# A change to a kernel

A Trainium2 kernel in raw Bass. Each change is traced through the code before it is run; then its result is given, and at the end why.

## The inputs

From the reference program:

~~~python
D_MODEL = 2048
BATCH = 1
SEQ = 128
DEPTH = 1
DEC_BATCH = 1
DEC_SEQ = 512
PAST_LEN = 128
GRID_W = 64
N_MOD = 6
EPS = 1e-6
GLA_HEADS = 4
GLA_DK = D_MODEL // 16
GLA_DV = D_MODEL // 8
GLA_KW = GLA_HEADS * GLA_DK
GLA_VW = GLA_HEADS * GLA_DV
GLA_RANK = 16
GLA_TAU = 16.0
GLA_CHUNK = 64
SWA_HEADS = 16
SWA_KV_HEADS = 4
SWA_GROUP = SWA_HEADS // SWA_KV_HEADS
SWA_HEAD_DIM = 64
SWA_QW = SWA_HEADS * SWA_HEAD_DIM
SWA_KVW = SWA_KV_HEADS * SWA_HEAD_DIM
WINDOW = 128
SWA_BLOCK = 128
ROPE_BASE = 10000.0
N_EXPERTS = 16
EXPERT_FF = D_MODEL // 2
CAPACITY_FACTOR = 2
IN_WIDTHS = (GLA_KW, GLA_KW, GLA_VW, GLA_VW, GLA_RANK, GLA_RANK, SWA_QW, SWA_KVW, SWA_KVW, D_MODEL, D_MODEL)
IN_DIM = 2 * GLA_KW + 2 * GLA_VW + 2 * GLA_RANK + SWA_QW + 2 * SWA_KVW + 2 * D_MODEL
kernel_name = 'hybrid_gla_swa_ec_diffusion_step'
~~~

The reference program's inputs, by name, type and shape:

~~~text
x_prompt: float32 [1, 128, 2048]
x_sample: float32 [1, 512, 2048]
state_gla_fwd: float32 [1, 1, 4, 128, 256]
state_gla_bwd: float32 [1, 1, 4, 128, 256]
cache_k: float32 [1, 1, 128, 4, 64]
cache_v: float32 [1, 1, 128, 4, 64]
c: float32 [1, 2048]
c_ctx: float32 [2048]
w_mod: float32 [1, 2048, 12288]
b_mod: float32 [1, 12288]
g_norm1: float32 [1, 2048]
w_in: float32 [1, 2048, 8736]
w_dec_f: float32 [1, 16, 512]
b_dec_f: float32 [1, 512]
w_dec_b: float32 [1, 16, 512]
b_dec_b: float32 [1, 512]
g_gla: float32 [1, 1024]
attn_sink: float32 [1, 16]
w_branch_a: float32 [1, 1024, 2048]
w_branch_b: float32 [1, 1024, 2048]
w_out: float32 [1, 2048, 2048]
g_norm2: float32 [1, 2048]
w_router: float32 [1, 2048, 16]
w_exp_gate: float32 [1, 16, 2048, 1024]
w_exp_up: float32 [1, 16, 2048, 1024]
w_exp_down: float32 [1, 16, 1024, 2048]
g_final: float32 [2048]
~~~

## The kernel

This version passes the check below. Parts that the changes do not touch are left out, as marked.

~~~python
from contextlib import ExitStack
import numpy as np
import concourse.bass as bass
from concourse import mybir
F32 = mybir.dt.float32
F32R = mybir.dt.float32r
I32 = mybir.dt.int32
U32 = mybir.dt.uint32
ALU = mybir.AluOpType
ACT = mybir.ActivationFunctionType
AX = mybir.AxisListType
ds = bass.ds
P = 128
D = 2048
KT = D // P
LAT, CTX = 512, 128
TOK = LAT + CTX
NT = TOK // P
EPS = 1e-6
BANK = 512
GH, GK, GV, RANK = 4, 128, 256, 16
# ... lines 22 to 27 left out
NE, FF = 16, 1024
FT = FF // P
CAP_L = 2 * LAT // NE
CAP_C = 2 * CTX // NE
CAP = CAP_L + CAP_C
COL_GV = 2 * GH * GK
COL_GR = COL_GV + GH * GV
COL_GA = COL_GR + GH * GV
COL_SQ = COL_GA + 2 * RANK
COL_SKV = COL_SQ + SH * HD
COL_GATE_A = COL_SKV + 2 * SKV * HD
COL_GATE_B = COL_GATE_A + D
GA_TILES = 3
SLOTS = 4
SLOT = 2048
# ... lines 43 to 59 left out
    return 2 * m + 1
EXP_G = 3 * 8
X1_BANKS = (5, 6, 7, 2, 3, 4)
# ... lines 63 to 69 stand in the diff
GRANULES_BY = (2, 4, 4, 4)
DVE_SQUARES = (2, 4)
SP = 4
AHEAD = 3
P_A = 0
P_GATE = P_A + 9 * KT
P_OUT = P_GATE + 4 * 48
MOD_ROWS = [[r for r in range(48) if 3 + 24 * (r // 24) + r % 24 * 21 // 24 == k] for k in range(48)]
GATE_PIECES = ((0, KT), (KT, 8), (KT + 8, KT), (2 * KT + 8, 8))
P_EXP = P_OUT + 4 * KT
# ... lines 80 to 88 left out
    same = i[:, None] // CH == i[None, :] // CH
# ... lines 90 to 92 left out
    before = np.where(i[None, :] >= i[:, None], 0.0, -1e30)
    after = np.where(i[None, :] <= i[:, None], 0.0, -1e30)
# ... lines 95 to 108 left out
U_PLACE = [(5, 0, 3, 0), (6, 0, 4, 0), (5, 1, 3, 0), (6, 1, 4, 0), (5, 0, 7, 3), (6, 0, 8, 4), (5, 1, 7, 3),
# ... lines 110 to 113 left out
        self.eng, self.sem, self.base, self.n = eng, sem, 0, 0
    def step(self, ins):
        ins.then_inc(self.sem, 1)
        self.n += 1
        self.eng.wait_ge(self.sem, self.base + self.n)
# ... lines 119 to 121 left out
        self.per = per
# ... lines 123 to 126 left out
def build(nc, T):
# ... lines 128 to 132 left out
    w_eg = T["w_exp_gate"][0].rearrange("e (g p k) n -> e g p k n", p=P, k=2)
    w_eu = T["w_exp_up"][0].rearrange("e (g p k) n -> e g p k n", p=P, k=2)
    w_ed = T["w_exp_down"][0].rearrange("e (k p) n -> e p k n", p=P)
# ... lines 136 to 143 left out
    def row_bcast(row, n=P):
        return row.partition_broadcast(n)
    with ExitStack() as ctx:
        def sb(name, shape, dt=F32):
            return ctx.enter_context(nc.sbuf_tensor(name, shape, dt))
        def sem(name):
            return ctx.enter_context(nc.semaphore(name))
        ps = ctx.enter_context(nc.psum_tensor("ps", [P, 8, BANK], F32))
        cst = sb("cst", [P, C_END])
        ring = sb("ring", [P, SLOTS, SLOT])
        hT = sb("hT", [P, KT, TOK])
        ar_at = nc.sbuf_base
        ar = sb("ar", [P, 30288])
        modc = sb("modc", [P, BANK])
        cond32 = sb("cond32", [P, KT, 32])
        stat = sb("stat", [P, 2 * NT])
        decay = sb("decay", [P, 4, NCH])
        rs_gla = sb("rs_gla", [P, NT * GH])
        sink = sb("sink", [P, SH])
# ... lines 163 to 169 stand in the diff
        part = decay
        fixT = soft[:, 0, 0:2, :].rearrange("p a b -> p (a b)").rearrange("p (b c) -> p b c", c=2)
        ident = cst[:, C_ID:C_ID + P]
        def area(at, *dims):
            n = int(np.prod(dims))
            v = ar[:, at:at + n]
            if len(dims) == 2:
                v = v.rearrange("p (a b) -> p a b", a=dims[0])
            if len(dims) == 3:
                v = v.rearrange("p (a b c) -> p a b c", a=dims[0], b=dims[1])
            return v
        def split_area(name, at, *dims):
            return nc.alloc_sbuf_tensor_at(name, [P, *dims], F32R, offset=ar_at + 4 * at)
        def hT_area(at, n):
            return hT[:, :, :].rearrange("p k t -> p (k t)")[:, at:at + n]
        modrow = area(29264, 2, BANK)
        junk, junk2 = area(8 * D, D), area(10752, D)
# ... lines 187 to 241 left out
        gt2 = area(28240, D)
# ... lines 243 to 249 left out
        tkT = area(27488, 2, ROWS)
        tkD = area(27584, 2, 16)
        tkI = area(27616, 16)
        aff_sums = area(27632, NT, 16)
        flip = cst[0:CAP_L, C_FLIP:C_FLIP + CAP_L]
# ... lines 255 to 279 stand in the diff
        mr_a, mr_d, s_mT, mb_ld, rows_ld, h_m = (
            sem("mod_rows_by_act"), sem("mod_rows_by_dve"),
            sem("mod_rows_transposed_then_summed"), sem("mod_bias"), sem("rows_loaded"), sem("h_modulated"))
# ... lines 283 to 310 left out
        n2_sq, n2_h, n2_tr, n2_cp, n2_st, lg_pe = (sem("x1_squares_summed_then_rooted"), sem("xs_normed"), sem("x1_transposed"),
                                                   sem("x1T_copied"), sem("x1_scaled_stored"), sem("logits_by_chunk"))
        af_e, af_r, af_tr, af_cp, tk_d, tk_tr, tk_cp = (sem("aff_exp"), sem("aff_rows"), sem("aff_transposed"),
                                                        sem("aff_copied"), sem("topk"), sem("topk_transposed"), sem("topk_ready"))
        gi_cp, xs_ld, xs_tr = sem("gather_index"), sem("xs_then_last_rows_gathered"), sem("xs_transposed")
        hd_s, hd_r, hd_tr, hd_cp, ye_r, ye_st = (
            sem("gate_silu"), sem("hidden_then_last_rows_summed"), sem("hidden_transposed"), sem("hidden_copied_then_last_squares_summed"),
            sem("expert_out"), sem("expert_added"))
        y_ld, y_sq, y_r = [sem(f"states_then_y_loaded{t}") for t in range(NT)], sem("y_rooted"), sem("y_ready")
# ... lines 320 to 324 left out
        def gate_split(sp, n, q, lo, hi):
            first = GATE_PIECES[q][0]
            def mod_sums(k):
                dve = sp.eng
                for r in MOD_ROWS[first + k]:
                    m, kk = r // 4, r % 4
# ... lines 331 to 390 left out
        def copy_pT(act, u):
            for i, _ in enumerate(unit_keys(units[u][0])[1]):
# ... lines 393 to 396 left out
                act.activation(pT_of(u, i), ps[:, turned_bank(n), :], ACT.Copy).then_inc(pt_cp, 1)
        def copy_o(act, u):
            t, g = units[u]
            act.wait_ge(pv_pe, u + 1)
            act.activation(swT[:, 2 * g:2 * g + 2, t * P:(t + 1) * P],
# ... lines 402 to 410 stand in the diff
            else:
                eng.wait_ge(piece_used, last + (SP + 1))
        class Split:
            def __init__(self, eng, high):
                self.eng, self.high = eng, high
            def pieces(self, first, turn, granule, gturn, src, lo, hi, beside=None):
                for k in range(lo, hi):
                    s, g = (first + k) % SP, granule(k) if callable(granule) else granule + k // 4
                    raw = ring[:, g % SLOTS, :].rearrange("p (k n) -> p k n", k=4)[:, k % 4, :]
                    if self.high:
                        if k % 4 == 0:
                            self.eng.wait_ge(slot_ready[g % SLOTS], gturn * 16 + 16 * (g // SLOTS + 1))
                        self.eng.wait_ge(piece_used, turn + (first + k + 1))
                        self.eng.activation(spW[:, s, 0, :], raw, ACT.Copy)
                        self.eng.activation(spX[:, s, 0, :], (src[k] if type(src) is dict else src[:, k, :]), ACT.Copy).then_inc(piece_high, 1)
                    else:
                        self.eng.wait_ge(piece_high, turn + (first + k + 1))
# ... lines 428 to 475 left out
        def _(sync):
            def load(g, src, dst=None):
                first, turn = g
# ... lines 479 to 485 left out
            def k2(v):
                return v.rearrange("p (k n) -> p k n", k=2)
            for t in range(NT):
                sync.dma_start(xrow[:, t, :], x_of[t]).then_inc(x_ld[t], 16)
            for m in (1, 0):
                for q in range(SECTIONS):
                    for j in range(4):
                        cols = slice(m * D + q * BANK, m * D + (q + 1) * BANK)
# ... lines 494 to 504 left out
            loaded = {"W": 0, "M": 0}
            for at, (kind, i) in enumerate(CHUNK_ORDER):
                block, j = loaded[kind] // 4, loaded[kind] % 4
                loaded[kind] += 1
                col = (0, BANK, 2 * BANK, 3 * BANK, COL_GR, COL_GR + BANK, COL_SKV, COL_SQ, COL_SQ + BANK)[i]
# ... lines 510 to 513 left out
            with sync.Fori(0, 4) as n:
                for j in range(12):
                    w, at = (w_a, w_b)[j // 6], j % 6
                    if at < 4:
                        src = w_in[:, 4 * at:4 * at + 4, ds(n * BANK + (COL_GATE_A, COL_GATE_B)[j // 6], BANK)]
                    else:
                        src = w[:, 4 * (at - 4):4 * (at - 4) + 4, ds(n * BANK, BANK)]
                    load((G_GATE + gate_place(j), n * 24), src, k4)
                    cols = ds(n * BANK + 5 * D, BANK) if j >= 8 else ds(n * (2 * BANK) + (3 * D + j // 4 * BANK), BANK)
                    load((G_GATE + mod_place(j), n * 24), w_mod[:, 4 * (j % 4):4 * (j % 4) + 4, cols], k4)
# ... lines 524 to 538 stand in the diff
            sync.wait_ge(piece_used, SP + P_EXP)
            for j in range(2, 5):
                expert(0, j)
# ... lines 542 to 555 stand in the diff
            sync.wait_ge(y_sto, 16 * (NT + 2))
        @block.gpsimd
        def _(pool):
            pool.dma_start(cst[:, 0:P], T["consts"][:, 0:P]).then_inc(rows_ld, 16)
            for at, src in ((0, T["c"][0]), (KT, T["c_ctx"]), (2 * KT, T["b_mod"][0, 0:2 * D]), (4 * KT, T["g_norm1"][0])):
                rows = src.rearrange("(k p) -> k p", p=P)
                pool.dma_start(cond[at:at + rows.shape[0], :], rows).then_inc(rows_ld, 16)
            def mod_load(dst, who, part, s, n=P):
                pool.dma_start(dst, row_bcast(mod_dram[who, part * D:(part + 1) * D], n)).then_inc(s, 16)
# ... lines 565 to 567 left out
            for who in range(2):
                pool.dma_start(mod_dram[who:who + 1, 2 * D:6 * D], T["b_mod"][0:1, 2 * D:6 * D]).then_inc(mb_ld, 16)
# ... lines 570 to 585 left out
            def load_state(s):
                h, dr = s // 2, s % 2
                src = T["state_gla_bwd" if dr else "state_gla_fwd"][0, 0, h]
# ... lines 589 to 641 left out
            for half in range(4):
                cols = slice(half * BANK, (half + 1) * BANK)
# ... lines 644 to 664 left out
            def store_x1(n):
                pool.wait_ge(wo_ev, NT * (n + 1))
                cols = slice(n * BANK, (n + 1) * BANK)
                pool.dma_start(y_dram.rearrange("(t p) d -> p t d", p=P)[:, :, cols], x1[:, :, cols]).then_inc(x1_st, 16)
            def store_scaled(n):
                pool.wait_ge(x1_sc, NT * (n + 1))
                cols = slice(n * BANK, (n + 1) * BANK)
# ... lines 672 to 720 left out
            with pool.Fori(0, NE - 2) as e:
# ... lines 722 to 727 left out
                pool.tensor_copy(sidx[:, :], idxT[0:CAP, ds(e, 1)]).then_inc(pool_step, 1)
# ... lines 729 to 735 left out
            pool.wait_ge(xs_tr, NE)
# ... lines 737 to 740 left out
            pool.wait_ge(pool_step, NE)
            gather(idxT[0:CAP, NE:NE + 1])
# ... lines 743 to 749 stand in the diff
                pool.dma_start(y_of[t], yrow[t]).then_inc(y_sto, 16)
            pool.wait_ge(y_sto, 16 * NT)
            pool.wait_ge(y_r, NT + 1)
            pool.indirect_dma_start(x_out[0], bass.IndirectOffsetOnAxis(ap=sidx[0:CAP_L, :], axis=0), last_rows[0:CAP_L, :], None)\
                .then_inc(y_sto, 16)
            pool.wait_ge(y_r, NT + 2)
            pool.indirect_dma_start(x_out[1], bass.IndirectOffsetOnAxis(ap=gidx[0:CAP_C, :], axis=0), last_prompt[0:CAP_C, :],
                                    None).then_inc(y_sto, 16)
        @block.tensor
        def _(pe):
            def slot(first, turn):
                s = first % SLOTS
                pe.wait_ge(slot_ready[s], turn * 16 + 16 * (first // SLOTS + 1))
                return ring[:, s, :]
            pe.sem_inc(slot_used, SLOTS)
            pe.sem_inc(piece_used, SP)
# ... lines 766 to 1066 left out
            for u, (t, g) in enumerate(units):
                _, blocks = unit_keys(t)
                first = first_block[u]
# ... lines 1070 to 1111 left out
            def mod_sum(n, part, bank_copied=None):
# ... lines 1113 to 1116 left out
                for i in range(4):
                    cols = slice(i % 2 * 2 * P, (i % 2 + 1) * 2 * P)
# ... lines 1119 to 1163 left out
            def x1_transposes(c, t):
                i = NT * c + t
                pe.wait_ge(x1_sc, i + 1)
                bank = X1_BANKS[i % 6]
# ... lines 1168 to 1217 left out
            def turned_rows(i, v):
                pe.transpose(ps[0:CAP_L, 7, i * ROWS:(i + 1) * ROWS], v[0:ROWS, 0:CAP_L], ident[0:ROWS, 0:ROWS]).then_inc(tk_tr, 1)
            def prompt_rows(i, v):
                return pe.matmul(ps[CAP_L:CAP, 7, i * ROWS:(i + 1) * ROWS], v[0:ROWS, 0:CAP_C], ident[0:ROWS, 0:ROWS],
                                 start=True, stop=True)
            pe.wait_ge(tk_d, 1)
            turned_rows(0, vals)
            prompt_rows(0, vals)
            pe.wait_ge(tk_d, 2)
            turned_rows(1, idxf)
            pe.wait_ge(tk_d, 3)
            pe.matmul(ps[0:CAP_L, 6, 0:2 * NE], flip, tkT[0:CAP_L, :, NE:2 * NE], start=True, stop=True).then_inc(tk_tr, 1)
# ... lines 1230 to 1302 stand in the diff
            def x_copies(t):
                for q in range(4):
                    act.wait_ge(h_tr, 4 * t + q + 1)
                    act.activation(hT[:, 4 * q:4 * q + 4, t * P:(t + 1) * P],
                                   ps[:, q, :].rearrange("p (k t) -> p k t", k=4), ACT.Copy).then_inc(h_cp, 1)
# ... lines 1308 to 1315 left out
            def mod_rows(section):
                act.wait_ge(slot_used, SLOTS + 4 * section + 4)
                act.activation(modrow[:, 0, :], ps[:, 7, :], ACT.Copy).then_inc(mr_a, 1)
# ... lines 1319 to 1583 left out
            def copy_x1T(c):
                for t in range(NT):
                    i = NT * c + t
                    act.wait_ge(n2_tr, i + 2)
                    act.activation(x1T[c][:, :, t * P:(t + 1) * P],
                                   ps[:, X1_BANKS[i % 6], :].rearrange("p (k t) -> p k t", k=4), ACT.Copy).then_inc(n2_cp, 1)
# ... lines 1590 to 1592 left out
            act.wait_ge(lg_pe, 1)
            act.activation(x1T[3][:, :, TOK:TOK + 2], kept[:, :, :], ACT.Copy)
            copy_x1T(3)
            act.wait_ge(n2_sq, 1)
            act.activation(stat[:, NT:2 * NT], stat[:, 0:NT], ACT.Sqrt, scale=1.0 / D, bias=epsb[:, :]).then_inc(n2_sq, 1)
            act.wait_ge(lg_pe, 4)
            act.activation(lgT[:, LAT:TOK + 2], ps[:, 1, 0:CTX + 2], ACT.Copy).then_inc(lg_cp, 1)
            act.wait_ge(lg_pe, 5)
            act.activation(lgT[:, 0:LAT], ps[:, 0, :], ACT.Copy).then_inc(lg_cp, 1)
            act.wait_ge(af_e, 1)
# ... lines 1603 to 1673 stand in the diff
        def _(dve):
            ch = Chain(dve, dve_step)
# ... lines 1676 to 1684 left out
            dve.sem_inc(mT_free, 1)
            dve.sem_inc(ye_free, 1)
            dve.sem_inc(ye_r, 1)
# ... lines 1688 to 1819 left out
            def state_chain(s, lo, hi):
# ... lines 1821 to 1824 left out
                for u in range(lo, hi):
                    c = order[u]
                    bank, half, made, _ = U_PLACE[u]
# ... lines 1828 to 1837 left out
                    src, dst = (8, 9) if u == 1 else (u - 2, u - 1)
# ... lines 1839 to 1842 left out
            def out_copies(h):
                for i, b in enumerate((2, 1, 0)):
# ... lines 1845 to 1847 left out
                    src = ps[:, b, 0:n * GV].rearrange("p (t v) -> p t v", t=n)
# ... lines 1849 to 1983 left out
            def scale_x1(n, b):
                cols, who = slice(n * BANK, (n + 1) * BANK), b // 4
# ... lines 1986 to 2055 left out
            dve.tensor_copy(tkT[0:CAP_L], ps[0:CAP_L, 7, 0:2 * ROWS].rearrange("p (v c) -> p v c", v=2)).then_inc(tk_d, 1)
            dve.wait_ge(tk_d, 3)
            dve.wait_ge(tk_tr, 3)
            first, turned = tkT[0:CAP_L, :, 0:NE], ps[0:CAP_L, 6, 0:2 * NE].rearrange("p (v c) -> p v c", v=2)
            ch.step(dve.tensor_tensor(tkD[0:CAP_L], first, turned, ALU.subtract))
            ch.step(dve.scalar_tensor_tensor(tkI[0:CAP_L, :], tkD[0:CAP_L, 0, :], 0.0, tkD[0:CAP_L, 1, :], ALU.is_ge, ALU.mult))
            ch.step(dve.tensor_tensor(tkI[0:CAP_L, :], tkI[0:CAP_L, :], turned[:, 1, :], ALU.add))
            dve.tensor_copy(gidx[0:CAP_L, :], tkI[0:CAP_L, 0:1])
            dve.wait_ge(tk_tr, 4)
            dve.tensor_copy(gidx[CAP_L:CAP, :], ps[CAP_L:CAP, 7, 5 * NE:5 * NE + 1]).then_inc(gi_cp, 1)
            ch.step(dve.tensor_copy(tkT[CAP_L:CAP], ps[CAP_L:CAP, 7, 0:2 * ROWS].rearrange("p (v c) -> p v c", v=2)))
            dve.tensor_copy(idxT[0:CAP_L, 0:NE], tkI[0:CAP_L, 0:NE])
            dve.tensor_copy(idxT[CAP_L:CAP, 0:NE], tkT[CAP_L:CAP, 1, 2 * NE:]).then_inc(tk_cp, 1)
            ch.step(dve.tensor_scalar(tkP[0:CAP_C, :], ps[0:CAP_C, 7, 2 * ROWS + ROWS - 1:3 * ROWS], -float(LAT), None, ALU.add))
# ... lines 2070 to 2097 stand in the diff
                to = ye[0:CAP, :].rearrange("r (k m) -> r k m", k=2)[:, :, lo // 2:hi // 2]
# ... lines 2099 to 2114 stand in the diff
                r = stat[:, NT + t:NT + t + 1]
# ... lines 2116 to 2193 stand in the diff
INS = ["x_prompt", "x_sample", "state_gla_fwd", "state_gla_bwd", "cache_k", "cache_v", "c", "c_ctx", "w_mod", "b_mod",
       "g_norm1", "w_in", "w_dec_f", "b_dec_f", "w_dec_b", "b_dec_b", "g_gla", "attn_sink", "w_branch_a",
       "w_branch_b", "w_out", "g_norm2", "w_router", "w_exp_gate", "w_exp_up", "w_exp_down", "g_final"]
OUTS = [("y_prompt", (1, CTX, D)), ("y_sample", (1, LAT, D)), ("ns_fwd", (1, 1, GH, GK, GV)),
        ("ns_bwd", (1, 1, GH, GK, GV)), ("nk", (1, 1, CTX, SKV, HD)), ("nv", (1, 1, CTX, SKV, HD))]
def kernel(**inputs):
# ... lines 2200 to 2204 left out
    T = {name: nc.dram_tensor(name, a.shape, F32, kind="ExternalInput").ap() for name, a in arrays.items()}
    for name, shape in OUTS:
        T[name] = nc.dram_tensor(name, shape, F32, kind="ExternalOutput").ap()
# ... lines 2208 to 2210 left out
~~~

## The check

Each version is built for the chip and then run in the instruction-level simulator with its race detector on. The run must end, and the outputs must be finite and agree with the reference within bounds. A version can fail by a data race, a semaphore race, a deadlock, NaN or inf, wrong values, a read of memory that it has not written, or a refusal by the build. The simulator fills memory that was never written with NaN and refuses most reads of bytes that still belong to an earlier tile.

## Change 1, to the kernel above

~~~diff
--- before.py
+++ after.py
@@ -63,7 +63,7 @@
 XW = D + 16
 PLACE = (0, 3, 1, 4, 2)
 ROWS = 3 * 16
-ESLOTS = 8
+ESLOTS = 16
 TA, TB = 3 * P, TOK - 3 * P
 SECTIONS = 4
 X_TRANSPOSE = {0: (0, 1), 1: (2,), 2: (3,)}
@@ -163,7 +163,7 @@
         soft = sb("soft", [P, 2, 5, GRP])
         aff = sb("aff", [P, 1, NT + 1, 16])
         idxT = sb("idxT", [P, NE + 2], U32)
-        gateT = sb("gateT", [P, NE])
+        gateT = sb("gateT", [P, 2, NE])
         epsb = sb("epsb", [P, 1])
         gidx = sb("gidx", [CAP, 1], U32)
         sidx = sb("sidx", [CAP, 1], U32)
@@ -255,25 +255,27 @@
         vals, idxf = area(26496, CAP), area(26576, CAP)
         idxu = area(26656, CAP).bitcast(U32)
         xs = area(0, XW)
-        xsT = split_area("split_xsT", XW, 2, KT, CAP)
-        hidT = split_area("split_hidT", XW + 2560, 2, FT, CAP)
-        hid = area(XW + 3840, FF)
-        ye = area(XW + 4864, D)
-        spE = split_area("split_experts", XW + 6912, SP, 2, SLOT)
-        exp_slot = [ring[:, 0, :], ring[:, 1, :]] + [hT_area(i * SLOT, SLOT) for i in range(5)] + [area(XW + 6912 + SP * 2 * SLOT, SLOT)]
+        xsT = area(XW, KT, CAP)
+        hidT = area(XW + 1280, 4, 2 * CAP_L)
+        hidT_c = area(XW + 1792, FT, CAP_C)
+        hid, hid_c = area(XW + 1920, BANK), area(XW + 1920 + BANK, BANK)
+        ye = area(XW + 2944, D)
+        ar_slot = [area(XW + 4992 + i * SLOT, SLOT) for i in range(9)]
+        exp_slot = [ring[:, 0, :], ring[:, 1, :]] + [hT_area(i * SLOT, SLOT) for i in range(5)] + ar_slot[4:] + ar_slot[:4]
         gfin = ring[:, 2, :]
         yrow = [area(0, D), arows, exp_slot[0], exp_slot[1], exp_slot[2]]
         y_part = ring[0:CAP, 3, :]
-        last_rows, last_prompt = area(XW, D), area(XW + 6912, D)
+        last_rows, last_prompt = exp_slot[3], exp_slot[4]
         tkP = area(27712, 1)
         s_cst = sem("consts_loaded")
         slot_ready = [sem(f"slot_ready{s}") for s in range(SLOTS)]
         slot_used = sem("slots_used")
-        exp_ready = [sem(f"expert_slot_ready{s}") for s in range(ESLOTS)]
+        exp_ready = [sem(f"expert_slots_ready{s}") for s in range(ESLOTS // 2)]
         piece_high, piece_ready, piece_used = sem("pieces_high"), sem("pieces_ready"), sem("pieces_used")
-        xs_first, up_half = sem("xs_first_transposed"), sem("up_half_product_then_last_banks")
-        mT_st, mT_free, mT_ld, xs_h, xs_l, hd_h = (sem("merged_stored"), sem("merged_free"), sem("merged_loaded"),
-                                                   sem("xs_high"), sem("xs_low"), sem("hidden_high_then_last_rows_squared"))
+        exp_used = sem("expert_weights_used")
+        xs_first, up_half = sem("xs_first_transposed"), sem("gate_then_prompt_products_then_last_banks")
+        mT_st, mT_free, mT_ld, xs_cp, hd_h = (sem("merged_stored"), sem("merged_free"), sem("merged_loaded"),
+                                              sem("xs_copied"), sem("last_rows_squared"))
         s_condT, s_condS, s_cond0, s_bg, s_eps = (sem("cond_transposed"), sem("cond_silu"), sem("cond_cleared"),
                                                   sem("cond_bias_copied"), sem("eps_set_then_squares_by_dve"))
         s_mT_rd, first_high = sem("mod_rows_read"), sem("first_weights_high")
@@ -402,9 +404,19 @@
                            ps[:, 6, 0:2 * P].rearrange("p (c q) -> p c q", c=2), ACT.Copy).then_inc(pv_cp, 1)
         def parts(*places):
             return [(k, ps[:, b, at * CAP:(at + n) * CAP].rearrange("p (k t) -> p k t", k=n)) for k, b, at, n in places]
-        xs_parts = parts((0, 0, 0, 6), (6, 1, 0, 6), (12, 2, 0, 4))
+        xs_parts = parts((0, 7, 0, 6), (6, 0, 0, 6), (12, 1, 0, 4))
         first_xs_parts = parts((0, 4, 0, 6), (6, 5, 0, 6), (12, 6, 0, 4))
-        hid_parts = parts((0, 2, 0, 4), (4, 3, 0, 4))
+        hid_parts = [(hidT[:, 0:2, :], ps[:, 3, 0:2 * P].rearrange("p (q r) -> p q r", q=2)),
+                     (hidT[:, 2:4, :], ps[:, 1, 0:2 * P].rearrange("p (q r) -> p q r", q=2)),
+                     (hidT_c, ps[:, 2, 0:P].rearrange("p (f r) -> p f r", f=FT))]
+        down_order = [h * 4 + q for q in range(4) for h in range(2)]
+        def exp_loaded(b, j):
+            g = EXP_G * b + j
+            return exp_ready[g % ESLOTS // 2], 32 * (g // ESLOTS + 1)
+        def exp_piece(b, j):
+            return exp_slot[(EXP_G * b + j) % ESLOTS]
+        half_rows = [slice(h * CAP_L, (h + 1) * CAP_L) for h in range(2)]
+        quarter_rows = [slice(32 * g, 32 * g + CAP_C) for g in range(4)]
         def bank_done(eng, done, before, b, last):
             if b < 4:
                 eng.wait_ge(done, before * 4 + (b + 1))
@@ -524,15 +536,16 @@
             with sync.Fori(0, 4) as n:
                 for j in range(4):
                     load((G_OUT + j, n * 4), w_out[:, 4 * j:4 * j + 4, ds(n * BANK, BANK)], k4)
-            def expert(e, j):
-                sync.wait_ge(piece_ready, e * EXP_G + (P_EXP + j + 1 - ESLOTS))
+            def expert(n, g):
+                if type(n) is not int or 2 * EXP_G * n + g >= ESLOTS:
+                    sync.wait_ge(exp_used, n * (2 * EXP_G) + (g + 1 - ESLOTS))
                 sync.sem_inc(loads_issued, 1)
-                at, out = ds(e, 1), exp_slot[j % ESLOTS]
+                at, j, s = ds(n * 2 + g // EXP_G, 1), g % EXP_G, g % ESLOTS
                 if j < 16:
-                    src = (w_eg, w_eu)[j // 8][at, j % 8, :, :, :].squeeze(0)
-                    sync.dma_start(k2(out), src).then_inc(exp_ready[j % ESLOTS], 16)
+                    src = (w_eg, w_eu)[j % 2][at, j // 2, :, :, :].squeeze(0)
+                    sync.dma_start(k2(exp_slot[s]), src).then_inc(exp_ready[s // 2], 16)
                 else:
-                    sync.dma_start(out, w_ed[at, :, j - 16, :].squeeze(0)).then_inc(exp_ready[j % ESLOTS], 16)
+                    sync.dma_start(exp_slot[s], w_ed[at, :, down_order[j - 16], :].squeeze(0)).then_inc(exp_ready[s // 2], 16)
             sync.wait_ge(slot_used, SLOTS + G_OUT + 16)
             for j in range(2):
                 expert(0, j)
@@ -542,14 +555,17 @@
             sync.wait_ge(x1_sc, 4 * NT)
             for j in range(5, 7):
                 expert(0, j)
+            sync.wait_ge(lg_pe, 5)
+            for j in range(7, 12):
+                expert(0, j)
             sync.wait_ge(xs_ld, 16)
-            with sync.Fori(0, NE - 1) as e:
-                for j in range(7, EXP_G):
-                    expert(e, j)
-                for j in range(7):
-                    expert(e + 1, j)
-            for j in range(7, EXP_G):
-                expert(NE - 1, j)
+            for j in range(12, ESLOTS):
+                expert(0, j)
+            with sync.Fori(0, NE // 2 - 1) as n:
+                for g in range(ESLOTS, 2 * EXP_G + ESLOTS):
+                    expert(n, g)
+            for g in range(ESLOTS, 2 * EXP_G):
+                expert(NE // 2 - 1, g)
             sync.wait_ge(kv_st, 32)
             for dr in range(2):
                 sync.wait_ge(st_out[dr], 16 * GH)
@@ -743,7 +759,7 @@
             pool.wait_ge(gi_cp, NE + 1)
             pool.indirect_dma_start(y_part, None, y_dram, bass.IndirectOffsetOnAxis(ap=sidx[:, :], axis=0)).then_inc(xs_ld, 16)
             for t in range(2, NT):
-                pool.wait_ge(piece_ready, (NE - 1) * EXP_G + (P_EXP + 16 + t - 2 + 1))
+                pool.wait_ge(exp_used, (NE - 1) * EXP_G + (10, 10, 12)[t - 2])
                 load_y(t)
             for t in range(NT):
                 pool.wait_ge(y_r, t + 1)
@@ -1230,73 +1246,115 @@
             mm = prompt_rows(1, idxf)
             mm = pe.transpose(ps[0:CAP_C, 7, 2 * ROWS:3 * ROWS], idxf[0:ROWS, 0:CAP_C], ident[0:ROWS, 0:ROWS])
             mm.then_inc(tk_tr, 1)
-            def xs_transposes(lo, hi, done, bank=0):
+            def xs_transposes(lo, hi, done, banks=(7, 0, 1)):
                 for k in range(lo, hi):
                     col = k % 2 * (D // 2) + k // 2 * P
-                    mm = pe.transpose(ps[:, bank + k // 6, (k % 6) * CAP:(k % 6 + 1) * CAP], ye[0:CAP, col:col + P],
+                    mm = pe.transpose(ps[:, banks[k // 6], (k % 6) * CAP:(k % 6 + 1) * CAP], ye[0:CAP, col:col + P],
                                       ident[0:CAP, 0:CAP])
                 mm.then_inc(done, 1)
             def hid_transposes(half):
-                for k in range(4):
-                    col = (4 * half + k) * P
-                    mm = pe.transpose(ps[:, 2 + half, k * CAP:(k + 1) * CAP], hid[0:CAP, col:col + P], ident[0:CAP, 0:CAP])
+                for q in (2 * half, 2 * half + 1):
+                    mm = pe.transpose(ps[:, (3, 1)[half], q % 2 * P:(q % 2 + 1) * P], hid[:, q * P:(q + 1) * P], ident)
+                mm.then_inc(hd_tr, 1)
+            def prompt_hid_transposes():
+                for f in range(FT):
+                    rows, q = quarter_rows[2 + f // 4], f % 4
+                    mm = pe.transpose(ps[:, 2, f * CAP_C:(f + 1) * CAP_C], hid_c[rows, q * P:(q + 1) * P], ident[rows, rows])
                 mm.then_inc(hd_tr, 1)
             pe.wait_ge(af_cp, 1)
             for i, (lo, hi, done) in enumerate(((0, 6, tk_tr), (6, 12, xs_first), (12, KT, xs_tr))):
                 pe.wait_ge(n2_h, i + 1)
-                xs_transposes(lo, hi, done, 4)
-            def expert_pe(e, last):
-                def gate_up(j, n, kks):
-                    bank, k0, s = 2 * (j // 8), 2 * (j % 8), j % SP
-                    for kk in kks:
-                        k = k0 + kk
-                        for x, w in ((0, 0), (0, 1), (1, 0)):
-                            for i in n:
-                                col = kk * FF + i * BANK
-                                mm = pe.matmul(ps[0:CAP, bank + i, :], xsT[:, x, k, :], spE[:, s, w, col:col + BANK],
-                                               start=(k == 0 and x == w), stop=(k == KT - 1 and x == 1))
+                xs_transposes(lo, hi, done, (4, 5, 6))
+            def expert_pe(n, b, last):
+                e = n * 2 + b
+                def loaded(j):
+                    s, count = exp_loaded(b, j)
+                    pe.wait_ge(s, n * (32 * 2 * EXP_G // ESLOTS) + count)
+                def sample_pair(p, kind):
+                    w = exp_piece(b, 2 * p + kind)
+                    for k in (2 * p, 2 * p + 1):
+                        for h, rows in enumerate(half_rows):
+                            col = k % 2 * FF + h * BANK
+                            mm = pe.matmul(ps[rows, kind, :], xsT[:, k, 0:CAP_L], w[:, col:col + BANK],
+                                           start=(k == 0), stop=(k == KT - 1), skip_group_check=True)
                     return mm
-                pe.wait_ge(xs_l, e + 1)
-                for j in range(16):
-                    pe.wait_ge(piece_ready, e * EXP_G + (P_EXP + j + 1))
-                    if j < 15:
-                        gate_up(j, (0, 1), (0, 1)).then_inc(piece_used, 1)
+                def prompt_pair(p):
+                    for k in (2 * p, 2 * p + 1):
+                        for g, rows in enumerate(quarter_rows):
+                            col = k % 2 * FF + g % 2 * BANK
+                            mm = pe.matmul(ps[rows, 2, :], xsT[:, k, CAP_L:CAP], exp_piece(b, 2 * p + g // 2)[:, col:col + BANK],
+                                           start=(k == 0), stop=(k == KT - 1), skip_group_check=True)
+                    return mm
+                for p in range(8):
+                    if p % 3 == 0:
+                        pe.wait_ge(xs_cp, e * 3 + (p // 3 + 1))
+                    loaded(2 * p)
+                    if p < 7:
+                        sample_pair(p, 0)
+                        sample_pair(p, 1)
+                        prompt_pair(p).then_inc(exp_used, 2)
                     else:
-                        gate_up(j, (0,), (0, 1)).then_inc(up_half, 1)
-                        gate_up(j, (1,), (0, 1)).then_inc(piece_used, 1)
-                pe.wait_ge(hd_r, 2 * e + 1)
-                hid_transposes(0)
-                pe.wait_ge(hd_s, e + 1)
+                        sample_pair(p, 0).then_inc(up_half, 1)
+                        prompt_pair(p).then_inc(up_half, 1)
+                        sample_pair(p, 1).then_inc(exp_used, 2)
                 if not last:
                     pe.wait_ge(n2_h, e + 4)
-                    xs_transposes(0, 12, xs_first)
-                pe.wait_ge(hd_r, 2 * e + 2)
+                    xs_transposes(0, 6, xs_first)
+                pe.wait_ge(hd_r, e * 3 + 2)
+                hid_transposes(0)
+                if not last:
+                    pe.wait_ge(hd_s, e * 2 + 1)
+                    xs_transposes(6, 12, xs_first)
+                pe.wait_ge(hd_r, e * 3 + 3)
                 hid_transposes(1)
+                prompt_hid_transposes()
                 pe.wait_ge(ye_r, e + 1)
-                if last:
-                    pe.wait_ge(y_sq, 2)
-                def down(k, n, x, w):
-                    return pe.matmul(ps[0:CAP, 4 + n, :], hidT[:, x, k, :], spE[:, (16 + k) % SP, w, n * BANK:(n + 1) * BANK],
-                                     start=(k == 0 and x == w), stop=(k == FT - 1 and x == 1))
-                for k in range(FT):
-                    pe.wait_ge(piece_ready, e * EXP_G + (P_EXP + 16 + k + 1))
-                    if k % 4 == 0:
-                        pe.wait_ge(hd_cp, 2 * e + (k // 4 + 1))
-                    if last and k == FT - 1:
-                        for n in range(4):
-                            for x, w in ((0, 0), (0, 1), (1, 0)):
-                                mm = down(k, n, x, w)
-                            mm.then_inc(up_half, 1)
-                    else:
-                        for x, w in ((0, 0), (0, 1), (1, 0)):
-                            for n in range(4):
-                                mm = down(k, n, x, w)
-                        mm.then_inc(piece_used, 1)
-                    if k == 0 and not last:
-                        xs_transposes(12, KT, xs_tr)
-            with pe.Fori(0, NE - 1) as e:
-                expert_pe(e, False)
-            expert_pe(NE - 1, True)
+                def sample_down(i, c):
+                    k, w = down_order[i], exp_piece(b, 16 + i)
+                    for h, rows in enumerate(half_rows):
+                        col = (2 * h + c) * BANK
+                        mm = pe.matmul(ps[rows, 4 + c, :], hidT[:, k % 4, half_rows[k // 4]], w[:, col:col + BANK],
+                                       start=(i == 0), stop=(i == FT - 1), skip_group_check=True)
+                    return mm
+                def prompt_down(i):
+                    k, w = down_order[i], exp_piece(b, 16 + i)
+                    for g, rows in enumerate(quarter_rows):
+                        mm = pe.matmul(ps[rows, 6, :], hidT_c[:, k, :], w[:, g * BANK:(g + 1) * BANK],
+                                       start=(i == 0), stop=(i == FT - 1), skip_group_check=True)
+                    return mm
+                pe.wait_ge(hd_cp, e * 3 + 1)
+                loaded(16)
+                for i in range(2):
+                    sample_down(i, 0)
+                    sample_down(i, 1)
+                pe.wait_ge(hd_cp, e * 3 + 2)
+                if not last:
+                    xs_transposes(12, KT, xs_tr)
+                for i in range(2, FT - 2 if last else FT):
+                    if i % 2 == 0:
+                        loaded(16 + i)
+                    sample_down(i, 0)
+                    sample_down(i, 1)
+                    if i == 2:
+                        pe.wait_ge(hd_cp, e * 3 + 3)
+                    prompt_down(i - 2).then_inc(exp_used, 1)
+                if not last:
+                    for i in range(FT - 2, FT):
+                        prompt_down(i).then_inc(exp_used, 1)
+                    return
+                loaded(16 + FT - 2)
+                for i in range(FT - 4, FT):
+                    mm = prompt_down(i)
+                mm.then_inc(up_half, 1)
+                for c in range(2):
+                    for i in range(FT - 2, FT):
+                        mm = sample_down(i, c)
+                    mm.then_inc(up_half, 1)
+            with pe.Fori(0, NE // 2 - 1) as n:
+                for b in range(2):
+                    expert_pe(n, b, False)
+            expert_pe(NE // 2 - 1, 0, False)
+            expert_pe(NE // 2 - 1, 1, True)
         @block.scalar
         def _(act):
             ch = Chain(act, act_step)
@@ -1603,71 +1661,49 @@
             act.activation(aff[:, 0, 0:NT], aff[:, 0, 0:NT], ACT.Exp).then_inc(af_e, 1)
             act.wait_ge(x1_st, 16 * 4)
             act.wait_ge(n2_st, 16 * 6)
-            def copy_xs(lo, hi):
-                for dst, src in xs_parts[lo:hi]:
-                    a = act.activation(xsT[:, 0, dst:dst + src.shape[1], :], src, ACT.Copy)
-                a.then_inc(xs_h, 1)
-            def copy_hid(e, half):
-                act.wait_ge(hd_tr, 2 * e + (half + 1))
-                dst, src = hid_parts[half]
-                act.activation(hidT[:, 0, dst:dst + 4, :], src, ACT.Copy).then_inc(hd_h, 1)
-            def split_expert(e, lo, hi):
-                for j in range(lo, hi):
-                    s = j % SP
-                    act.wait_ge(exp_ready[j % ESLOTS], e * (16 * EXP_G // ESLOTS) + 16 * (j // ESLOTS + 1))
-                    act.wait_ge(piece_used, e * EXP_G + (P_EXP + j + 1))
-                    act.activation(spE[:, s, 0, :], exp_slot[j % ESLOTS], ACT.Copy).then_inc(piece_high, 1)
-            split_expert(0, 0, AHEAD)
+            def copy_xs(part):
+                dst, src = part
+                act.activation(xsT[:, dst:dst + src.shape[1], :], src, ACT.Copy).then_inc(xs_cp, 1)
+            def copy_hid(e, part):
+                act.wait_ge(hd_tr, e * 3 + (part + 1))
+                dst, src = hid_parts[part]
+                act.activation(dst, src, ACT.Copy).then_inc(hd_cp, 1)
+            def silu(e):
+                act.wait_ge(up_half, e * 2 + 1)
+                act.activation(hid, ps[:, 0, :], ACT.Silu).then_inc(hd_s, 1)
+                act.wait_ge(up_half, e * 2 + 2)
+                act.activation(hid_c[64:112, :], ps[0:48, 2, :], ACT.Silu).then_inc(hd_s, 1)
             for i, done in enumerate((tk_tr, xs_first, xs_tr)):
                 act.wait_ge(done, 1 if i else 5)
-                dst, src = first_xs_parts[i]
-                act.activation(xsT[:, 0, dst:dst + src.shape[1], :], src, ACT.Copy).then_inc(xs_h if i else af_cp, 1)
+                copy_xs(first_xs_parts[i])
             def y_square(t):
                 act.wait_ge(y_ld[t], 16 * GH // 2 + 16 if t < 4 else 16)
-                if t < 2:
-                    act.wait_ge(ye_r, NE)
-                    junk = ps[:, 4:8, :]
-                else:
-                    act.wait_ge(hd_cp, 2 * NE)
-                    junk = ps[:, 0:4, :]
+                act.wait_ge(hd_cp, 3 * NE)
+                junk = ps[:, 0:4, :]
                 ch.step(act.activation(junk.rearrange("p b n -> p (b n)"), yrow[t], ACT.Square, accum_out=stat[:, t:t + 1]))
                 act.activation(stat[:, NT + t:NT + t + 1], stat[:, t:t + 1], ACT.Sqrt, scale=1.0 / D,
                                bias=epsb[:, :]).then_inc(y_sq, 1)
             def expert_act(e, last):
-                split_expert(e, AHEAD, 13)
-                act.wait_ge(piece_used, e * EXP_G + (SP + P_EXP + 8))
-                act.activation(hid[0:CAP, :], ps[0:CAP, 0:2, :].rearrange("p b n -> p (b n)"), ACT.Silu).then_inc(hd_s, 1)
+                silu(e)
+                for part in range(3):
+                    copy_hid(e, part)
                 if last:
-                    split_expert(e, 13, 16)
-                    y_square(0)
-                    split_expert(e, 16, 17)
-                    y_square(1)
-                    split_expert(e, 17, 19)
-                else:
-                    split_expert(e, 13, 19)
-                copy_hid(e, 0)
-                copy_hid(e, 1)
-                if last:
-                    split_expert(e, 19, 21)
-                    for t in range(2, NT):
+                    for t in range(NT):
                         y_square(t)
-                        split_expert(e, 19 + t, 20 + t)
                     return
-                act.wait_ge(xs_first, e + 2)
-                copy_xs(0, 2)
-                split_expert(e, 19, 20)
+                for i in range(2):
+                    act.wait_ge(xs_first, e * 2 + (i + 2))
+                    copy_xs(xs_parts[i])
                 act.wait_ge(xs_tr, e + 2)
-                copy_xs(2, 3)
-                split_expert(e, 20, EXP_G)
-                split_expert(e + 1, 0, AHEAD)
+                copy_xs(xs_parts[2])
             with act.Fori(0, NE - 1) as e:
                 expert_act(e, False)
             expert_act(NE - 1, True)
-            for n in range(4):
-                act.wait_ge(hd_r, 2 * NE + n + 1)
+            for i, n in enumerate((0, 2, 1, 3)):
+                act.wait_ge(hd_r, 3 * NE + i + 1)
                 act.activation(ps[0:CAP, n, :], ye[0:CAP, n * BANK:(n + 1) * BANK], ACT.Square,
                                accum_out=part[0:CAP, n, 0:1]).then_inc(hd_h, 1)
-            act.wait_ge(hd_cp, 2 * NE + 1)
+            act.wait_ge(hd_cp, 3 * NE + 1)
             act.activation(part[0:CAP, 1, 1:2], part[0:CAP, 0, 1:2], ACT.Sqrt, scale=1.0 / D,
                            bias=epsb[0:CAP, :]).then_inc(hd_h, 1)
         @block.vector
@@ -2070,28 +2106,28 @@
             dve.memset(idxT[:, NE:NE + 1], 0).then_inc(tk_cp, 1)
             dve.wait_ge(tk_cp, 2)
             dve.tensor_copy(idxT[0:CAP_C, NE:NE + 1], tkP[0:CAP_C, :]).then_inc(tk_cp, 1)
-            dve.tensor_tensor(gateT[0:CAP_L, :], first[:, 0, :], turned[:, 0, :], ALU.max)
-            dve.tensor_copy(gateT[CAP_L:CAP, :], tkT[CAP_L:CAP, 0, 2 * NE:]).then_inc(tk_cp, 1)
-            def low_xs(some_parts):
-                for dst, src in some_parts:
-                    n = src.shape[1]
-                    a = dve.tensor_tensor(xsT[:, 1, dst:dst + n, :], src, xsT[:, 0, dst:dst + n, :].bitcast(F32),
-                                          ALU.subtract)
-                return a
-            def hid_product(half):
-                cols = slice(half * BANK, (half + 1) * BANK)
-                dve.tensor_tensor(hid[0:CAP, cols], hid[0:CAP, cols], ps[0:CAP, 2 + half, :], ALU.mult).then_inc(hd_r, 1)
-            def low_hid(e, half):
-                dve.wait_ge(hd_h, 2 * e + (half + 1))
-                dst, src = hid_parts[half]
-                dve.tensor_tensor(hidT[:, 1, dst:dst + 4, :], src, hidT[:, 0, dst:dst + 4, :].bitcast(F32),
-                                  ALU.subtract).then_inc(hd_cp, 1)
-            def low_expert(e, lo, hi):
-                for j in range(lo, hi):
-                    s = j % SP
-                    dve.wait_ge(piece_high, e * EXP_G + (P_EXP + j + 1))
-                    dve.tensor_tensor(spE[:, s, 1, :], exp_slot[j % ESLOTS], spE[:, s, 0, :].bitcast(F32), ALU.subtract)\
-                       .then_inc(piece_ready, 1)
+            ch.step(dve.memset(gateT[:, 1, :], 0.0))
+            for rows in half_rows:
+                dve.tensor_tensor(gateT[rows, 0, :], first[:, 0, :], turned[:, 0, :], ALU.max)
+            dve.tensor_copy(gateT[quarter_rows[2], 1, :], tkT[CAP_L:CAP, 0, 2 * NE:])
+            dve.tensor_copy(gateT[quarter_rows[3], 1, :], tkT[CAP_L:CAP, 0, 2 * NE:]).then_inc(tk_cp, 1)
+            def hid_products(e, col):
+                dve.wait_ge(hd_s, e * 2 + 2)
+                v = hid_c[64:112, :]
+                dve.scalar_tensor_tensor(v, v, gateT[64:112, 1, col], ps[64:112, 2, :], ALU.mult, ALU.mult).then_inc(hd_r, 1)
+                dve.wait_ge(exp_used, e * EXP_G + 16)
+                for half in range(2):
+                    v = hid[:, half * 2 * P:(half + 1) * 2 * P]
+                    dve.scalar_tensor_tensor(v, v, gateT[:, 0, col], ps[:, 1, half * 2 * P:(half + 1) * 2 * P],
+                                             ALU.mult, ALU.mult).then_inc(hd_r, 1)
+            def sample_rows(h, c):
+                lo = (2 * h + c.start) * BANK
+                cols = slice(lo, lo + (c.stop - c.start) * BANK)
+                src = ps[half_rows[h], 4 + c.start:4 + c.stop, :].rearrange("p b n -> p (b n)")
+                return dve.tensor_tensor(ye[0:CAP_L, cols], src, gt2[0:CAP_L, cols], ALU.mult)
+            def prompt_rows(g):
+                cols = slice(g * BANK, (g + 1) * BANK)
+                return dve.tensor_tensor(ye[CAP_L:CAP, cols], ps[quarter_rows[g], 6, :], gt2[CAP_L:CAP, cols], ALU.mult)
             def norm_xs(lo, hi):
                 def halves(v):
                     return v[0:CAP, lo:hi].rearrange("r (m k) -> r k m", k=2)
@@ -2099,16 +2135,10 @@
                 dve.scalar_tensor_tensor(to, halves(xs), xs[0:CAP, D:D + 1], halves(arows), ALU.mult, ALU.add).then_inc(n2_h, 1)
             dve.wait_ge(br_ld, 64)
             dve.wait_ge(ga_is, 1)
-            low_expert(0, 0, 2)
             dve.wait_ge(xs_ld, 16)
             norm_xs(0, 768)
             norm_xs(768, 1536)
             norm_xs(1536, D)
-            dve.wait_ge(af_cp, 2)
-            low_xs(first_xs_parts[:1]).then_inc(xs_l, 1)
-            low_expert(0, 2, AHEAD)
-            dve.wait_ge(xs_h, 2)
-            low_xs(first_xs_parts[1:])
             def y_scale(t):
                 dve.wait_ge(gf_ld, 16)
                 dve.wait_ge(y_sq, t + 1)
@@ -2116,78 +2146,53 @@
                 ch.step(dve.reciprocal(r, r))
                 dve.scalar_tensor_tensor(yrow[t], yrow[t], r, gfin, ALU.mult, ALU.mult).then_inc(y_r, 1)
             def last_expert_dve(e):
-                low_expert(e, AHEAD, 17)
-                y_scale(0)
-                low_expert(e, 17, 18)
-                dve.wait_ge(hd_s, e + 1)
-                dve.wait_ge(up_half, e + 1)
-                hid_product(0)
-                dve.wait_ge(piece_used, e * EXP_G + (SP + P_EXP + 16))
-                hid_product(1)
-                low_hid(e, 0)
-                low_expert(e, 18, 19)
-                low_hid(e, 1)
-                low_expert(e, 19, 20)
-                y_scale(1)
-                for t in range(2, NT):
-                    low_expert(e, 18 + t, 19 + t)
-                    if t > 2:
-                        y_scale(t - 1)
-                low_expert(e, 23, EXP_G)
-                y_scale(NT - 1)
+                hid_products(e, slice(e, e + 1))
+                for t in range(NT):
+                    y_scale(t)
                 dve.wait_ge(ye_free, e + 1)
                 dve.wait_ge(xs_ld, 16 * (NE + 1))
-                def add_part(n):
+                def add_part(i, n):
                     cols = slice(n * BANK, (n + 1) * BANK)
-                    dve.wait_ge(ye_r, NE + n + 1)
+                    dve.wait_ge(ye_r, NE + i + 1)
                     dve.tensor_tensor(ye[0:CAP, cols], ye[0:CAP, cols], y_part[:, cols], ALU.add).then_inc(hd_r, 1)
-                for n in range(4):
-                    cols = slice(n * BANK, (n + 1) * BANK)
-                    dve.wait_ge(up_half, NE + n + 1)
-                    dve.scalar_tensor_tensor(ye[0:CAP, cols], ps[0:CAP, 4 + n, :], gateT[0:CAP, e:e + 1], gt2[0:CAP, cols],
-                                             ALU.mult, ALU.mult).then_inc(ye_r, 1)
-                    if n:
-                        add_part(n - 1)
-                add_part(3)
-                dve.wait_ge(hd_r, 2 * NE + 4)
+                quarters = (0, 2, 1, 3)
+                dve.wait_ge(up_half, 2 * NE + 1)
+                for g in range(4):
+                    prompt_rows(g)
+                for i, n in enumerate(quarters):
+                    if i % 2 == 0:
+                        dve.wait_ge(up_half, 2 * NE + 2 + i // 2)
+                    sample_rows(n // 2, slice(n % 2, n % 2 + 1)).then_inc(ye_r, 1)
+                    if i:
+                        add_part(i - 1, quarters[i - 1])
+                add_part(3, 3)
+                dve.wait_ge(hd_r, 3 * NE + 4)
                 for n in range(2):
                     cols = slice(2 * n * BANK, 2 * (n + 1) * BANK)
                     a = dve.tensor_tensor(last_rows[0:CAP, cols], ye[0:CAP, cols], gfin[0:CAP, cols], ALU.mult)
                 ch.step(a)
-                dve.wait_ge(hd_h, 2 * NE + 4)
+                dve.wait_ge(hd_h, 4)
                 dve.tensor_reduce(part[0:CAP, 0, 1:2], part[0:CAP, :, 0:1].rearrange("p c t -> p t c"), AX.X, ALU.add)\
                    .then_inc(hd_cp, 1)
-                dve.wait_ge(hd_h, 2 * NE + 5)
+                dve.wait_ge(hd_h, 5)
                 r = part[0:CAP, 1, 1:2]
                 ch.step(dve.reciprocal(r, r))
                 v = last_rows[0:CAP_L, :]
                 dve.tensor_scalar(v, v, r[0:CAP_L, :], None, ALU.mult).then_inc(y_r, 1)
                 dve.tensor_scalar(last_prompt[0:CAP_C, :], last_rows[CAP_L:CAP, :], r[CAP_L:CAP, :], None, ALU.mult).then_inc(y_r, 1)
             def expert_dve(e):
-                low_expert(e, AHEAD, 10)
                 dve.wait_ge(xs_ld, e * 16 + 32)
                 dve.wait_ge(ye_free, e + 1)
                 norm_xs(0, D)
-                low_expert(e, 10, 18)
-                dve.wait_ge(hd_s, e + 1)
-                dve.wait_ge(up_half, e + 1)
-                hid_product(0)
-                dve.wait_ge(piece_used, e * EXP_G + (SP + P_EXP + 16))
-                hid_product(1)
-                low_hid(e, 0)
-                low_expert(e, 18, 19)
-                low_hid(e, 1)
-                dve.wait_ge(xs_h, 2 * e + 3)
-                low_xs(xs_parts[:2])
-                low_expert(e, 19, 20)
-                dve.wait_ge(xs_h, 2 * e + 4)
-                low_xs(xs_parts[2:]).then_inc(xs_l, 1)
-                low_expert(e, 20, EXP_G)
-                low_expert(e + 1, 0, AHEAD)
-                dve.wait_ge(piece_used, e * EXP_G + (SP + P_EXP + EXP_G))
+                hid_products(e, ds(e, 1))
+                dve.wait_ge(exp_used, e * EXP_G + EXP_G)
+                dve.wait_ge(xs_tr, e + 2)
                 dve.wait_ge(g2_ld, 32)
-                dve.scalar_tensor_tensor(ye[0:CAP, :], ps[0:CAP, 4:8, :].rearrange("p b n -> p (b n)"),
-                                         gateT[0:CAP, ds(e, 1)], gt2[0:CAP, :], ALU.mult, ALU.mult).then_inc(ye_r, 1)
+                for g in range(4):
+                    prompt_rows(g)
+                for h in range(2):
+                    a = sample_rows(h, slice(0, 2))
+                a.then_inc(ye_r, 1)
             with dve.Fori(0, NE - 1) as e:
                 expert_dve(e)
             last_expert_dve(NE - 1)
~~~

### Trace

1. Hunks in order.
 - `ESLOTS` goes from 8 to 16. `gateT` gains a plane.
 - The arena is laid out again: plain F32 `xsT`, `hidT`, `hidT_c`, `hid`, `hid_c`, `ye`, nine `ar_slot`s. `exp_ready` becomes one semaphore per slot pair; `exp_used` and `xs_cp` are new; `xs_h`, `xs_l` go.
 - `xs_parts` moves to PSUM banks 7, 0, 1. `hid_parts` uses banks 3, 1, 2.
 - sync: expert loads wait on `exp_used`; pieces 7 to 11 are issued after `lg_pe` 5, 12 to 15 after `xs_ld` 16.
 - pool: `load_y` waits on `exp_used`.
 - PE: gate goes to bank 0, up to bank 1, prompt to bank 2, down to banks 4 to 6, by row halves and quarters.
 - ACT: no weight split; silu, three hidden copies, three xs copies.
 - DVE: gate folded into the hidden product; the low-part work and its waits go.

2. Arena. XW = 2064. `xsT` covers 2064 to 3344, `hidT` to 3856, `hidT_c` to 3984, `hid` and `hid_c` to 5008, `ye` to 7056, nine slots to 25488. Nothing overlaps, and the old layout reached 2064+6912+16384+2048 = 27408, so the same ground was already in use. The early loads into `ar_slot[4:]` (15248 to 25488) after `lg_pe` 5 depend on where `x1`, `x1T` and `lgT` lie, on left-out lines. That point stays open without a finding.

3. Do the load counts agree? A pair of experts has 48 pieces over 16 slots, three turns, and each pair semaphore gains 32 a turn: `32 * 2 * EXP_G // ESLOTS` = 96. For n=0, b=1, j=0: g=24, slot 8, semaphore 4, count 64, correct. Release: pairs 0 to 7 add 2 each to `exp_used` (16), and eight `prompt_down`s add 1 each (24). g=16 waits for 1 and is met after p=0 has used both pieces. n=7 issues g 16 to 47, expert 15 at most. A next-turn load into a pair cannot fill an earlier count, because `loaded` has passed 32 before either piece is released. Closed.

4. Last-expert reuse: expert 15 has g = 24+j, so slots 0, 1, 2 end with j = 8, 9, 10. The waits (10, 10, 12) cover these. `last_rows` (slot 3, j=11) and `last_prompt` (slot 4, j=12) are written after the final `up_half` increments, later still in PE order. Closed.

5. Legality and values. Half rows start at 0 and 64, quarter rows at 0, 32, 64, 96, so each accumulation group has its own quadrants. The Trainium skill's PSUM page says `first_mm` clears per bank and written quadrant, so the `start` flags do not clear one another. The silu reads `ps[0:48, 2, :]`, whose rows 16 to 31 hold older full-height transposes (bank 2 is in `X1_BANKS`); those rows meet the zero written by `dve.memset(gateT[:, 1, :], 0.0)`. `down_order` gives k = h*4+q, matching `hidT[:, k % 4, half_rows[k // 4]]`. The indices fit.

6. Hidden counters: `hd_r` 3 per expert, `hd_tr` 3, `hd_cp` 3, `hd_s` 2, `up_half` 2. The tail uses 3*NE+1 to 3*NE+4 for `hd_r` and 1 to 5 for `hd_h`, which now has no other increments. `ye_r` is 16 before the last expert, and `add_part` waits for 17 on. These agree.

7. Bank 0 inside one expert. Silu of bank 0 waits `up_half` 2e+1, and `xs_transposes(6, 12, ...)` into bank 0 waits `hd_s` 2e+1. Bank 1: DVE reads it after `exp_used` 24e+16, `hid_transposes(1)` waits `hd_r` 3e+3, and `xs_transposes(12, KT)` waits `hd_cp` 3e+2. Ordered within the expert.

8. Does anything order the next expert's first writes into banks 0 and 1 behind ACT's copies of the transposed xs out of them? ACT's trip e runs `silu(e)`, `copy_hid` 0, 1, 2, then `copy_xs(xs_parts[0])` (bank 7), `[1]` (bank 0), `[2]` (bank 1), each adding 1 to `xs_cp`. The three first copies brought it to 3, so trip e=0 makes 4, 5, 6.

 PE at expert 1, p=0, runs `pe.wait_ge(xs_cp, e * 3 + (p // 3 + 1))`, value 4. That is met when bank 7 alone has been copied. The next wait is `loaded(0)`, on a weight DMA released through sync by PE's own `exp_used`. Then `sample_pair(0, 0)` writes bank 0 and `sample_pair(0, 1)` writes bank 1, both with `start=(k == 0)`. The waits for 5 and 6 come only at p=3 and p=6.

9. Could an earlier PE wait cover those copies? In expert 0, PE waits `hd_cp` 1, 2 and 3, and the last of these is raised by `copy_hid(e, 2)`, before any `copy_xs` on ACT. The `hd_r`, `hd_s` and `ye_r` waits are older. DVE's `xs_tr` wait follows the transposes, not the copies, and PE does not wait for that DVE work until the next down. No chain remains. Before the change `pe.wait_ge(xs_l, e + 1)` covered the whole set; `low_xs(xs_parts[2:]).then_inc(xs_l, 1)` went with it. ACT reading bank 0 and PE writing it, all quadrants, are therefore unordered.

10. Trips: expert 0 is safe, since its transposes used banks 4 to 6. Expert 1 waits for 4 with copies 5 and 6 outstanding; expert 8 waits for 25 with 26 and 27 outstanding; expert 15 waits for 46 with 47 and 48 outstanding. The downs in between usually give ACT time, but elapsed time is no order. The skill's PSUM page says the chip does not arbitrate two engines on one bank and quadrant, reads included, so a semaphore must separate them.

11. Also, at e=0 `norm_xs(0, D)` overwrites `ye` after `xs_ld` 32 and `ye_free` 1; the removed `xs_h` wait used to follow the first transposes. Whether the pool's gather waits on `xs_tr` is on left-out lines, so this stays open.

12. Weighing: load counts, release counts, indices and last-expert reuse hold. Steps 8 to 10 give a conflict independent of unseen lines: PE's gate and up products for expert 1 onward may start in banks 0 and 1 while ACT's copies of `xs_parts[1]` and `[2]` are still unordered with them. A detector that follows semaphore order should report it at expert 1, before values come to be compared. The forecast is a data race on PSUM.

Verdict before the run: it fails with a data race (chance of passing: 10 in 100).

### Result

The version failed with a data race.

~~~text
PsumBankConflict: PSUM bank conflict (core 0): PE WRITE(ps) and the earlier PE WRITE(ps) both use PSUM bank 2, partitions 0-31, and nothing orders them: the earlier instruction is PE instruction #8137 and engine PE is only synchronized with PE instructions through #8117. PSUM collision: two Tensor Engine matmuls from different row tiles (stationary operands at SBUF partitions 64 and 96, tiling mode 32x128) write the same PSUM bank quadrant (partitions 0-127 and 0-127) without ordering. The PE array runs different row tiles of one tiling mode concurrently; on trn2 this is NRT error 1004 (PSUM_COLLISION) at 4 or more fp32 columns per matmul and silently wrong sums at 1-2 columns.
Prior Instruction I-8816 :  PE Matmult out=[dt.float32@ps_set+1072:[[4096, 128], [1, 16]]] in=[dt.float32@cst_set+192640:[[3009, 16], [1, 16]], dt.float32@ar_set+1943312:[[30288, 16], [1, 128]]] start_tensor_calc=True stop_tensor_calc=True is_transpose=True tile_size=(32, 128) tile_position=(64, 0) 
Current Instruction I-8817 :  PE Matmult out=[dt.float32@ps_set+1088:[[4096, 128], [1, 16]]] in=[dt.float32@cst_set+288960:[[3009, 16], [1, 16]], dt.float32@ar_set+2912144:[[30288, 16], [1, 128]]] start_tensor_calc=True stop_tensor_calc=True is_transpose=True tile_size=(32, 128) tile_position=(96, 0) 
~~~

## Trying a fix

No step of the trace found this. The prior write, I-8816, has its operands at partition 64, tile position (64, 0); the current one, I-8817, at 96, tile position (96, 0). Each has 16 rows and writes 16 columns of bank 2, 128 partitions. In the change's `prompt_hid_transposes`, f=3 reads `quarter_rows[2]` and f=4 `quarter_rows[3]`: two row tiles, one bank, and queue order does not separate them. The repair needs one row tile. Four transposes of `hid_c[64:112]` supply it without another bank; zero-gated rows 80 to 95 are skipped when copied. Pieces then arrive as 2q+h, which is the index i of `down_order`. Another unordered pair of bank accesses, found by steps 8 to 10, is mended too: all three `xs_cp` counts precede the gate.

~~~diff
--- before.py
+++ after.py
@@ -409,5 +409,5 @@
         hid_parts = [(hidT[:, 0:2, :], ps[:, 3, 0:2 * P].rearrange("p (q r) -> p q r", q=2)),
                      (hidT[:, 2:4, :], ps[:, 1, 0:2 * P].rearrange("p (q r) -> p q r", q=2)),
-                     (hidT_c, ps[:, 2, 0:P].rearrange("p (f r) -> p f r", f=FT))]
+                     (hidT_c, ps[:, 2, 0:2 * P].rearrange("p (f r) -> p f r", f=FT)[:, :, 0:CAP_C])]
         down_order = [h * 4 + q for q in range(4) for h in range(2)]
         def exp_loaded(b, j):
@@ -1258,7 +1258,6 @@
                 mm.then_inc(hd_tr, 1)
             def prompt_hid_transposes():
-                for f in range(FT):
-                    rows, q = quarter_rows[2 + f // 4], f % 4
-                    mm = pe.transpose(ps[:, 2, f * CAP_C:(f + 1) * CAP_C], hid_c[rows, q * P:(q + 1) * P], ident[rows, rows])
+                for q in range(4):
+                    mm = pe.transpose(ps[:, 2, q * 64:q * 64 + 48], hid_c[64:112, q * P:(q + 1) * P], ident[64:112, 64:112])
                 mm.then_inc(hd_tr, 1)
             pe.wait_ge(af_cp, 1)
@@ -1286,7 +1285,6 @@
                                            start=(k == 0), stop=(k == KT - 1), skip_group_check=True)
                     return mm
+                pe.wait_ge(xs_cp, e * 3 + 3)
                 for p in range(8):
-                    if p % 3 == 0:
-                        pe.wait_ge(xs_cp, e * 3 + (p // 3 + 1))
                     loaded(2 * p)
                     if p < 7:
@@ -1318,7 +1316,7 @@
                     return mm
                 def prompt_down(i):
-                    k, w = down_order[i], exp_piece(b, 16 + i)
+                    w = exp_piece(b, 16 + i)
                     for g, rows in enumerate(quarter_rows):
-                        mm = pe.matmul(ps[rows, 6, :], hidT_c[:, k, :], w[:, g * BANK:(g + 1) * BANK],
+                        mm = pe.matmul(ps[rows, 6, :], hidT_c[:, i, :], w[:, g * BANK:(g + 1) * BANK],
                                        start=(i == 0), stop=(i == FT - 1), skip_group_check=True)
                     return mm
~~~

All four prompt transposes start at partition 64 with 48 rows, so one row tile writes bank 2. They use 240 columns, and the copy takes eight strips of 16, 32 apart. The `xs_cp` wait asks only for copies that follow earlier PE work, so it adds no cycle. The risks are a non-finite value in the skipped rows, which likely hold old finite sums, and faults in the tail that the early stop hid. A pass is more likely than not. Chance of passing: 66 in 100.

The patched version passed the check.

The run confirms that one row tile in bank 2 and the earlier `xs_cp` wait pass together; neither mend was run alone, and no chip ran it. Both order or remove real conflicts, so this is a cure. "They use 240 columns" is wrong: 4 × 48 = 192 are written, within a span of 240. "The repair needs one row tile" is too strict: a second bank, or a wait between the two groups, would separate them too. Given up from expert 1 on: the gate's first products overlapping the copy out of bank 1; their overlap with the copy out of bank 0 was the conflict itself. The finite old sums were a guess at left-out lines.

## Why change 1 failed

The rule is from the skill's PSUM page: different row tiles of one tiling mode may not write one bank and quadrant at the same time, and software must order them. The message says that the PE array runs different row tiles of one tiling mode concurrently. Before the change `hid_transposes` read `hid[0:CAP, ...]`, 80 rows from partition 0, so its transposes shared one row tile. The fault is real on trn2: at 16 fp32 columns per write the message gives error 1004 (not run here).

The trace in hindsight. The outcome was reached by a wrong cause. No step took up `prompt_hid_transposes`; step 5 checked the quadrants of the accumulating matmuls and missed the row tiles of these transposes.

Step 12 is false where it says "should report it at expert 1", meaning PE against ACT in banks 0 and 1; the report is PE against PE in bank 2.

Steps 8 to 10 recount correctly (wait 4, copies 5 and 6 outstanding) and describe an ordering gap that printed lines support, though no run showed it. One clause of step 9 is false: PE waits for later DVE work before the next down, first by `pe.wait_ge(n2_h, e + 4)` or, in the last expert, by the `hd_r` wait. Both come after the gate and up products, so the gap stands.

Steps 2 and 11 rested on left-out lines; the passing run reported nothing there.

To carry over. When a change adds small transposes or matmuls whose operands start at different 32-partition groups, list each one's row tile and output bank: two row tiles of one tiling mode that write the same bank and quadrant need a wait or an explicit drain between them, even on one engine, unless the writes are moved to one row tile or to separate banks or quadrants.
